# A change to a kernel

A Trainium2 kernel in raw Bass. Each change is traced through the code before it is run; then its result is given, and at the end why.

## The inputs

From the reference program:

~~~python
D_MODEL = 1024
BATCH = 1
SEQ = 1024
DEPTH = 1
DEC_BATCH = 8
DEC_SEQ = 1
PAST_LEN = 8192
PAGE_SIZE = 128
N_MEM = 256
CHUNK = 64
CONV_W = 4
EPS = 1e-6
GDN_HEADS = 8
GDN_DK = 128
GDN_DV = 128
GDN_QK = GDN_HEADS * GDN_DK
GDN_V = GDN_HEADS * GDN_DV
GDN_CONV_CH = 2 * GDN_QK + GDN_V
SSM_DINNER = 2 * D_MODEL
SSM_HEADDIM = 64
SSM_HEADS = SSM_DINNER // SSM_HEADDIM
SSM_GROUPS = 8
SSM_DSTATE = 128
SSM_BC = SSM_GROUPS * SSM_DSTATE
SSM_CONV_CH = SSM_DINNER + 2 * SSM_BC
X_HEADS = 4
X_HEADDIM = D_MODEL // X_HEADS
D_FF = 4 * D_MODEL
IN_SPLITS = (GDN_CONV_CH, GDN_V, GDN_HEADS, GDN_HEADS, SSM_DINNER, SSM_CONV_CH, SSM_HEADS, D_MODEL, D_MODEL)
IN_COLS = GDN_CONV_CH + GDN_V + 2 * GDN_HEADS + SSM_DINNER + SSM_CONV_CH + SSM_HEADS + 2 * D_MODEL
kernel_name = "hybrid_gdn_ssd_memxattn_step"
~~~

The reference program's inputs, by name, type and shape:

~~~text
x_prompt: float32 [1, 1024, 1024]
x_sample: float32 [8, 1, 1024]
mem_prompt: float32 [1, 256, 1024]
state_gdn_conv: float32 [1, 8, 3, 3072]
state_gdn: float32 [1, 8, 8, 128, 128]
state_ssm_conv: float32 [1, 8, 3, 4096]
state_ssm: float32 [1, 8, 32, 64, 128]
cache_mem_k: float32 [1, 8, 256, 4, 256]
cache_mem_v: float32 [1, 8, 256, 4, 256]
g_mix: float32 [1, 1024]
w_in: float32 [1, 1024, 12336]
gdn_conv_w: float32 [1, 4, 3072]
gdn_A_log: float32 [1, 8]
gdn_dt_bias: float32 [1, 8]
gdn_norm_w: float32 [1, 128]
w_gdn_up: float32 [1, 1024, 1024]
ssm_conv_w: float32 [1, 4, 4096]
ssm_conv_b: float32 [1, 4096]
ssm_dt_bias: float32 [1, 32]
ssm_A_log: float32 [1, 32]
ssm_D: float32 [1, 32]
ssm_norm_w: float32 [1, 2048]
w_ssm_up: float32 [1, 2048, 1024]
w_out: float32 [1, 1024, 1024]
g_mem: float32 [1, 1024]
w_mk: float32 [1, 1024, 1024]
w_mv: float32 [1, 1024, 1024]
g_x: float32 [1, 1024]
w_cq: float32 [1, 1024, 1024]
w_co: float32 [1, 1024, 1024]
g_ff: float32 [1, 1024]
w_ff_up: float32 [1, 1024, 4096]
w_ff_down: float32 [1, 4096, 1024]
g_final: float32 [1024]
~~~

## The kernel

This version passes the check below. Parts that the changes do not touch are left out, as marked.

~~~python
from contextlib import ExitStack
import concourse.bass as bass
from concourse import mybir
F32 = mybir.dt.float32
F32R = mybir.dt.float32r
ALU = mybir.AluOpType
ACT = mybir.ActivationFunctionType
AX_X = mybir.AxisListType.X
P = 128
def wait(eng, sem, value):
    if isinstance(value, int) and value <= 0:
        return
    eng.wait_ge(sem, value)
class Banks:
# ... lines 15 to 25 left out
    def bank(self, name):
        return self.place[name][0]
    def before(self, name, it=0):
        b, n = self.place[name]
        return self.base[b] + it * self.per[b] + n
    def after(self, name, it=0):
        b, n = self.place[name]
        return it * self.per[b] + (self.base[b] + n + 1)
# ... lines 34 to 37 left out
class Lane:
    def __init__(self, eng, sem):
        self.eng, self.sem, self.n = eng, sem, 0
    def step(self, ins):
        if ins is self.eng:
            ins.sem_inc(self.sem, 1)
# ... lines 44 to 53 left out
def hybrid_step(nc, io):
    x_prompt, x_sample, mem_prompt = io["x_prompt"], io["x_sample"], io["mem_prompt"]
    T, D = x_prompt.shape[1:]
    NB = x_sample.shape[0]
    NT = T + NB
    KT = D // P
    NC = T // P
    NG = 3
    GW = NT // NG
# ... lines 63 to 68 left out
    SG_N = 8
    HPG = SH_N // SG_N
# ... lines 71 to 85 left out
    with ExitStack() as ctx:
        place = {}
        def sb(name, cols, rows=P):
            place[name] = (nc.sbuf_base + 31) // 32 * 32
            return ctx.enter_context(nc.sbuf_tensor(name, [rows, cols], F32))
        def sem(name):
            return ctx.enter_context(nc.semaphore(name))
        def overlay(name, under, at_, cols):
            return nc.alloc_sbuf_tensor_at(name, [P, cols], F32, offset=place[under] + 4 * at_)[:, :]
        def scratch(name, shape):
            return nc.dram_tensor(name, shape, F32).ap()
        d_xT = scratch("d_xT", [KT, P, NT])
        d_rows = scratch("d_rows", [SH_N + GH_N, T])
        d_gb8 = scratch("d_gb8", [2, GH_N * NB])
        d_mg = scratch("d_mg", [KT, P, NT])
        d_yb = scratch("d_yb", [SDI // P, P, NT])
# ... lines 102 to 107 stand in the diff
        eps = sb("eps", 1)
        mstat, mrn = sb("mstat", 2), sb("mrn", 2)
        VT_N = 5 * KT + SDI // P + 1
        vt = sb("vt", VT_N)
        tables = sb("tables", 7 * P + NB * P + CT_N * 29 + GH_N * 5 * NC + SG_N * 4 * NC * HPG)
# ... lines 113 to 121 left out
        sh = table(SG_N * 4 * NC * HPG)
# ... lines 123 to 138 left out
        cut = [0]
# ... lines 140 to 148 left out
        bank_full = {b: sem(f"bank_full{b}") for b in range(3, 8)}
# ... lines 150 to 182 left out
        mg_ready, mg_stored = sem("mg_ready"), [sem(f"mg_stored{i}") for i in range(2)]
        sp_step = sem("sp_step")
        csb_loaded = [sem(f"csb_loaded{i}") for i in range(3)]
# ... lines 186 to 193 stand in the diff
        scw_ready, shx_ready, shs_ready, sdec_exp, ecs_ready, ml_ready, ssd_ready, yz_ready, yb_ready = (
            sem(n) for n in ("scw_ready", "shx_ready", "shs_ready", "sdec_exp", "ecs_ready", "ml_ready",
                             "ssd_ready", "yz_ready", "yb_ready"))
        y8sq_ready, ysq_ready, yroot_ready, yrn_ready, ys_ready, bc8_ready = (
            sem(n) for n in ("y8sq_ready", "ysq_ready", "yroot_ready", "yrn_ready", "ys_ready", "bc8_ready"))
# ... lines 199 to 209 stand in the diff
        mx_ready, rs_ready, p_ready = (sem(n) for n in ("mx_ready", "rs_ready", "p_ready"))
        kprod_ready, s8_ready, m4_ready, p4_ready = (
# ... lines 212 to 220 left out
        cut[0] = 0
# ... lines 222 to 244 left out
        cut[0] = XH_AT
# ... lines 246 to 248 left out
        cut[0] = 0
# ... lines 250 to 276 left out
        cut[0] = raw_at
# ... lines 278 to 284 left out
        cut[0] = 0
# ... lines 286 to 290 left out
        cut[0] = raw_at
# ... lines 292 to 294 left out
        cut[0] = 0
# ... lines 296 to 302 left out
        xdt, xdd = carve(T * 2), carve(T * 2)
        cbm = carve(T)
        stmp = cbm[:, 0:4 * P]
# ... lines 306 to 315 left out
        bc8 = table(2 * P)[0:NB, :]
# ... lines 317 to 320 left out
        xdts, ysm, y8, sq8, r8, z8 = (table(2 * NB) for _ in range(6))
        assert tcut[0] <= (7 + NB) * P
        cut[0] = 0
        x1 = carve(KT * NT)
        x1v = x1.rearrange("p (k t) -> p k t", k=KT)
        mg = carve(KT * NT)
        mgv = mg.rearrange("p (k t) -> p k t", k=KT)
# ... lines 328 to 345 left out
        MT, XD = M_N // P, D // XH_N
        assert MT == 2 and XD == 2 * P and KT * P == XH_N * XD and NB == 2 * XH_N
        x_scale = float(XD) ** -0.5
        cut[0] = KT * NT
# ... lines 350 to 372 left out
        def part(buf, at_, n):
            at_[0] += n
            return buf[:, at_[0] - n:at_[0]]
        qtok = part(dreg, cut2, D)
# ... lines 377 to 379 left out
        Vtok = part(dreg, cut2, MT * D).rearrange("p (t c) -> p t c", t=MT)
# ... lines 381 to 391 left out
        cut[0] = KT * NT
# ... lines 393 to 398 left out
        gfin = carve(D)
# ... lines 400 to 427 left out
        names += [("od", 5), ("n8", 3), ("to0", 6), ("to1", 7)]
# ... lines 429 to 436 left out
            return sum(n(s) for s in STEPS[:i]), sum(n(s) for s in STEPS[:i + 1])
        snames = [("rw", 3)] + [(n, 3 + (i + 1) % 5) for i, n in enumerate(
# ... lines 439 to 446 stand in the diff
        def sfills(step):
            n = lambda s: SFILL[s.rstrip("0123456789")]
            i = SSTEPS.index(step)
            return sum(n(s) for s in SSTEPS[:i]), sum(n(s) for s in SSTEPS[:i + 1])
        KV_N, MEM_T = 2 * KT, 2 * MT
        KFILL = {"cb": 12, "decode": 28, "norm": 16}
        KSTEPS = ["cb"] + [f"scan{c}" for c in range(NC)] + ["fs", "decode", "norm"]
# ... lines 454 to 456 left out
        assert kfills("norm")[1] == KV_N * KT
        mem_plan = Banks(ssm_plan.next_base(SG_N), ["xst", "xr8", "qt0", "qt1"])
# ... lines 459 to 461 left out
        for m, (h, s) in enumerate(HALVES):
# ... lines 463 to 507 left out
        def cols(ap, c):
            return ap[:, c * P:(c + 1) * P]
        def half(ap, j):
            return ap[:, j * 512:(j + 1) * 512].rearrange("p (c i) -> p c i", c=4)
        def spread(col, n=P):
            return col.unsqueeze(2).broadcast_to([col.shape[0], col.shape[1], n])
# ... lines 514 to 517 left out
        def _(sp):
            def load_slab(base, it, k, src):
                wait(sp, proj_full, 3 * it + 3 * (base + k - 1))
                if not isinstance(it, int):
                    sp.sem_inc(sp_step, 1)
                sp.dma_start(slabv[k % 2], src).then_inc(slab_loaded[k % 2], 16)
            def par(dst, src, loaded=params_loaded):
                sp.dma_start(dst, src).then_inc(loaded, 16)
# ... lines 526 to 553 left out
            for b in range(3, 8):
                sp.wait_ge(bank_taken[b], setup_plan.after([n for n in setup_plan.place if n.startswith("xt")
                                                            and setup_plan.bank(n) == b][-1]))
            sp.dma_start(d_xT.rearrange("k p t -> p k t"), xT).then_inc(stored, 16)
# ... lines 558 to 565 left out
            sp.dma_start(gb8[:, :], d_gb8[0].partition_broadcast(P)).then_inc(params_loaded, 16)
            sp.dma_start(bb8[:, :], d_gb8[1].partition_broadcast(P)).then_inc(params_loaded, 16)
            for kind in ("gdn", "ssm"):
                sp.dma_start(io[f"s_{kind}_conv"][0, :, 0:CW - 2, :], io[f"state_{kind}_conv"][0, :, 1:CW - 1, :]
                             ).then_inc(copies_done, 16)
# ... lines 571 to 600 left out
            def merged_store(j, i):
                sp.wait_ge(mg_ready, j + i + 1)
                sp.sem_inc(sp_step, 1)
                sp.dma_start(d_mg[bass.ds(j + i, 1)].rearrange("o p t -> p (o t)"), mgst[i]).then_inc(mg_stored[i], 16)
# ... lines 605 to 627 left out
            def ssm_slab(g, u):
                col = [g * P + (c_xbc + SDI), g * 2 * P + c_xbc, g * 2 * P + (c_xbc + P),
                       g * P + (c_xbc + SDI + SG_N * P), g * 2 * P + c_z, g * 2 * P + (c_z + P)][u]
# ... lines 631 to 634 left out
            def csb_load(g, q):
                last, group = ("y7", "y3", "y5", "y1")[q], g if q == 3 else g - 1
                if not (isinstance(group, int) and group < 0):
                    sp.wait_ge(bank_full[ssm_plan.bank(last)], ssm_plan.after(last, group))
                    if not isinstance(group, int):
                        sp.sem_inc(sp_step, 1)
                sp.dma_start(mlq[q].rearrange("p (r t) -> p r t", r=HPG),
                             d_rows[bass.ds(HPG * g, HPG), q * 2 * P:(q + 1) * 2 * P].partition_broadcast(P)
# ... lines 643 to 648 stand in the diff
                    sp.sem_inc(sp_step, 1)
                pc, sc = io["p_ssm_conv"][0, 0], io["s_ssm_conv"][0, :, CW - 2, :]
                for a, n, col in ((0, P, SDI), (P, 2 * P, 0), (3 * P, P, SDI + SG_N * P)):
# ... lines 652 to 654 left out
            def stores(g):
                sp.wait_ge(y8sq_ready, g + 1)
                if not isinstance(g, int):
                    sp.sem_inc(sp_step, 1)
# ... lines 659 to 663 left out
                if not isinstance(g, int):
                    sp.sem_inc(sp_step, 1)
# ... lines 666 to 690 left out
            def body(g, first, more, then):
                if not more:
                    sp.wait_ge(proj_full, 3 * W_KV)
                    sp.dma_start(memtok, mem_prompt[0].rearrange("(t p) c -> p t c", p=P)).then_inc(mem_loaded, 16)
                    kv_slab(1)
                row_stores(g)
                if not first:
# ... lines 698 to 701 left out
                ssd_load(g)
                if more:
# ... lines 704 to 719 stand in the diff
                    ssm_slab(g + 2, 1)
            body(0, True, True, True)
            with sp.Fori(1, SG_N - 2) as g:
                body(g, False, True, True)
            body(SG_N - 2, False, True, False)
            body(SG_N - 1, False, False, False)
            def gateb_load(j, i):
                wait(sp, sum_taken, 3 * j + (V_UPB + 3 * (i - 1)))
                if not isinstance(j, int):
                    sp.sem_inc(sp_step, 1)
                sp.dma_start(tgate2[i], d_gateb[bass.ds(j + i, 1)].rearrange("o p t -> p (o t)")
                             ).then_inc(gateb_loaded[i], 16)
            sp.wait_ge(yb_stored, 64 * SG_N // 2)
            for s in range(3, KV_N):
                kv_slab(s)
                if 4 <= s < 4 + KT:
                    sp.dma_start(xnv[:, s - 4, :], d_yb[s - 4]).then_inc(yb_loaded[0], 16)
            def upb_first(m):
                load_slab(W_UPB, 0, m, w_sup[m // 2][:, :, m % 2 * P:(m % 2 + 1) * P])
            upb_first(0)
            upb_first(1)
            stores(SG_N - 1)
            for i, (name, tok) in enumerate((("p_mem_k", Ktok), ("p_mem_v", Vmade))):
                sp.wait_ge(memt_taken, MEM_T * (i + 2))
                sp.dma_start(io[name][0, 0].rearrange("(t p) h d -> p t (h d)", p=P), tok).then_inc(mem_stored, 16)
            sp.drain().then_inc(phase_done, 1)
            sp.wait_ge(phase_done, 20)
            sp.wait_ge(yb_stored, 64 * SG_N)
            sp.wait_ge(mem_stored, 32)
# ... lines 749 to 753 left out
            for i in range(2):
                sp.wait_ge(gateb_stored[i], 16 * KT // 2)
# ... lines 756 to 762 stand in the diff
                    gateb_load(j, i)
                    for u in range(2):
# ... lines 765 to 771 stand in the diff
                for i in range(2):
                    load_slab(W_OUT, j, i, w_out[:, :, bass.ds(j * P + i * P, P)])
            def split_slab(base, it, k, src):
                n = base - W_SPLIT + k
                if isinstance(it, int) and it + n < 2:
# ... lines 777 to 779 left out
                if not isinstance(it, int):
                    sp.sem_inc(sp_step, 1)
                sp.dma_start(slabv[k % 2], src).then_inc(slab_loaded[k % 2], 16)
            def split_slabs(base, w, first=0):
                wv = w.rearrange("(k p) c -> p k c", p=P)
                for pair0 in range(first, 1):
# ... lines 786 to 794 left out
                split_slab(W_CO, 0, i, w_co[:, :, i * P:(i + 1) * P])
            def query_rows(h, s):
# ... lines 797 to 804 stand in the diff
                for name, slot, loaded in (("cache_mem_k", kc[s], kq_loaded[s]), ("cache_mem_v", vc[s], vc_loaded[s])):
                    if slot is kc[s]:
                        sp.wait_ge(s8_ready, 2 * h + s + 1)
                        query_rows(h + 1, s)
                    else:
                        sp.wait_ge(bank_full[attn_plan.bank(f"os_{h}{s}")], attn_plan.after(f"os_{h}{s}"))
                    sp.dma_start(slot, io[name][0, h * 2 + s + 2].rearrange("(t p) h d -> p t (h d)", p=P)
                                 ).then_inc(loaded, 16)
            split_slabs(W_CO, io["w_co"][0], first=1)
            for q in range(FQ_N):
# ... lines 815 to 821 stand in the diff
                if c < NC:
                    sp.dma_start(io["y_prompt"][0, c * P:(c + 1) * P, :], ytok[:, c, :]).then_inc(y_stored, 16)
# ... lines 824 to 826 left out
            sp.wait_ge(mem_stored, 32)
            sp.wait_ge(copies_done, 32)
        @block.tensor
        def _(pe):
            def hand(plan, name, it, mms):
                b = plan.bank(name)
                wait(pe, bank_taken[b], plan.before(name, it))
                for mm in mms(psum[:, b, :]):
                    last = mm
                last.then_inc(bank_full[b], 1)
            def taken(plan, name, it=0):
                pe.wait_ge(bank_taken[plan.bank(name)], plan.after(name, it))
# ... lines 839 to 844 left out
            def across(bank, rn, cs, at=0):
                for c in cs:
                    if c < NC:
                        yield pe.matmul(bank[:, (c % 4) * P:(c % 4 + 1) * P], rn(c).broadcast_to([P, P]), ident[:, :],
                                        start=True, stop=True)
                    else:
                        yield pe.matmul(bank[:, at:at + NB], rn(c).broadcast_to([P, P]), ident[:, P - NB:P],
# ... lines 852 to 885 left out
            for kind, i in X_ORDER:
# ... lines 887 to 893 left out
                for t in range(3 * i, 3 * i + 3):
                    if kind == "xs":
                        pe.wait_ge(x_scaled, t + 1)
                    rows = P if t < NC else NB
# ... lines 898 to 944 left out
            def body(h, more):
# ... lines 946 to 1030 left out
                for c in range(NC):
# ... lines 1032 to 1053 left out
                    if c % 4 == 3:
                        mm.then_inc(bank_full[7], 1)
# ... lines 1056 to 1093 left out
            def bcxz(g, m0, m1):
                project_parts(6 * g, W_SSM, m0, m1, lambda u, n: (proj_taken, 18 * g + (A_SSM + 3 * u + n - 2)),
                              6 * [(xh, xl)])
# ... lines 1097 to 1154 left out
            def body(g, more):
# ... lines 1156 to 1178 left out
                hand(G, "t8", g, lambda bk: (
                    pe.transpose(bk[0:NB, i * P:(i + 1) * P], t[:, T:NT], ident[:, :]) for i, t in enumerate((bT, cT))))
# ... lines 1181 to 1187 left out
                for c in range(NC):
# ... lines 1189 to 1193 left out
                    def outputs(bk, c=c):
                        for r in range(HPG):
                            head = slice(r * HD, (r + 1) * HD)
                            yield pe.matmul(bk[:, head], cols(mlq[c // 2], 2 * r + c % 2),
                                            xdt[:, 2 * P * c:2 * P * (c + 1)][:, head], start=True, stop=True)
# ... lines 1199 to 1203 left out
                        pe.wait_ge(z_ready, 2 * g + 2)
                    if c % 2:
                        hand(G, f"tz{c // 2}", g, lambda bk, c=c: (
# ... lines 1207 to 1233 stand in the diff
                    bcxz(g + 1, a, z - 8)
                else:
                    fill("norm")
                for p in range(4):
                    pe.wait_ge(ys_ready, NC * g + 2 * p + 2)
                    hand(G, f"to{p}", g, lambda bk, p=p: (
                        pe.transpose(cols(bk, i), yt[:, (2 * p + i % 2) * 2 * P + (i // 2) * P:][:, 0:P], ident[:, :])
                        for i in range(4)))
                    if more:
                        bcxz(g + 1, z - 8 + 2 * p, z - 6 + 2 * p)
                pe.wait_ge(y8sq_ready, g + 1)
                hand(G, "n8", g, lambda bk: (
# ... lines 1246 to 1248 left out
            with pe.Fori(1, SG_N - 1) as g:
                body(g, True)
            body(SG_N - 1, False)
# ... lines 1252 to 1256 left out
            for b in range(3, 6):
                pe.wait_ge(bank_taken[b], ssm_plan.next_base(SG_N)[b])
# ... lines 1259 to 1322 left out
            def sample_out(h, s, k0, k1):
# ... lines 1324 to 1334 left out
                if k1 == KT:
                    mm.then_inc(bank_full[G.bank(name)], 1)
# ... lines 1337 to 1353 left out
            for m, (h, s) in enumerate(HALVES):
                before = HALVES[m - 1] if m else None
                pe.wait_ge(p_ready, 2 * h + s + 1)
                for t in range(MT):
                    hand(G, f"pt{t}_{h}{s}", 0, lambda bk, t=t, s=s: (
                        pe.transpose(cols(bk, c), pr[s][:, c, t * P:(t + 1) * P], ident[:, :]) for c in range(4)))
                pe.wait_ge(s8_ready, 2 * h + s + 1)
                hand(G, f"st_{h}{s}", 0, lambda bk, s=s: (
                    pe.transpose(bk[0:XH_N, t * P:(t + 1) * P], s8[s][:, t, :], ident[:, :]) for t in range(MT)))
                if h + 1 < XH_N:
# ... lines 1364 to 1370 stand in the diff
                    hand(G, f"o{k}_{h}{s}", 0, lambda bk, k=k, h=h: (
                        pe.matmul(bk, Vtok[:, t, h * XD + k * P:h * XD + (k + 1) * P], PT[:, t, :],
                                  start=(t == 0), stop=(t == MT - 1)) for t in range(MT)))
                pe.wait_ge(p4_ready, 2 * h + s + 1)
                hand(G, f"pb_{h}{s}", 0, lambda bk, s=s: (
                    pe.matmul(bk[:, t * XH_N:(t + 1) * XH_N], e4[s][0:XH_N, t * P:(t + 1) * P],
                              ident[0:XH_N, 0:XH_N], start=True, stop=True) for t in range(MT)))
# ... lines 1378 to 1380 left out
            def out_before(j, u, n):
                if isinstance(j, int) and j + u == 0 and n == 2:
# ... lines 1383 to 1394 left out
            for q in range(FQ_N):
                base, v0, a0 = W_FU + 2 * KT * q, V_FU + V_Q * q, A_END + A_Q * q
                project_all(base, lambda j, u, n: (sum_taken, v0 - 2 + n) if isinstance(j, int) and j + u == 0 else
# ... lines 1398 to 1400 left out
                project_all(base + KT, lambda j, u, n: (proj_taken, a0 + A_Q - 2 + n) if isinstance(j, int) and j + u == 0 else
# ... lines 1402 to 1410 left out
        def _(act):
            def got(plan, name, it=0):
                b = plan.bank(name)
                act.wait_ge(bank_full[b], plan.after(name, it))
                return psum[:, b, :]
            def move(plan, name, it, dst, src, func=ACT.Copy, **kw):
                act.activation(dst, src(got(plan, name, it)), func, **kw).then_inc(bank_taken[plan.bank(name)], 1)
# ... lines 1418 to 1443 left out
            def high_x(n):
                part = slice(n * GW, (n + 1) * GW)
                act.activation(rounded(xh[:, :, part]), xnv[:, :, part], ACT.Copy).then_inc(xhi_ready, 1)
            def squares_of(i):
                act.wait_ge(x_loaded[i], 16 * 3)
                for t in range(3 * i, 3 * i + 3):
                    rows = P if t < NC else NB
                    act.activation(xjunk[t][0:rows], xload[0:rows, t, :].rearrange("p (k i) -> p k i", k=KT), ACT.Square,
                                   accum_out=stat[0:rows, t:t + 1]).then_inc(sq_ready if t < NC else xs8_ready, 1)
# ... lines 1453 to 1480 left out
            for b in range(3, 8):
                act.wait_ge(bank_taken[b], S0.after([n for n in S0.place if n.startswith("xs") and S0.bank(n) == b][-1]))
# ... lines 1483 to 1489 left out
            act.wait_ge(bank_taken[S0.bank("sc2")], S0.after("sc2"))
# ... lines 1491 to 1508 left out
            act.wait_ge(bank_taken[S0.bank("csr1")], S0.after("csr1"))
# ... lines 1510 to 1517 left out
            act.wait_ge(bank_taken[S0.bank("dtx")], S0.after("dtx"))
# ... lines 1519 to 1528 left out
            def stores(h):
                act.wait_ge(bank_taken[G.bank("su7")], G.after("su7", h))
                act.dma_start(io["p_gdn"][0, 0, bass.ds(h, 1)].rearrange("o k e -> k (o e)"), Sst[0]
                              ).then_inc(S_stored, 16)
                act.wait_ge(bank_taken[G.bank("oo1")], G.after("oo1", h))
# ... lines 1534 to 1551 left out
            def body(h, first, more):
# ... lines 1553 to 1563 left out
                act.wait_ge(bank_taken[G.bank("rw")], G.after("rw", h))
# ... lines 1565 to 1593 left out
                for j in range(2):
                    act.wait_ge(bank_taken[G.bank(f"tq{j}")], G.after(f"tq{j}", h))
# ... lines 1596 to 1620 left out
                act.activation(so8, got(G, "od", h)[:, 0:NB], ACT.Square).then_inc(sq8_ready, 1)
# ... lines 1622 to 1639 left out
            def gates(pair, first, last):
                def outputs_high(part_):
                    act.wait_ge(oa_stored, 16 * GH_N)
                    act.wait_ge(oa_loaded[part_], 16 * 4)
# ... lines 1644 to 1681 left out
            def stanh(g, u):
# ... lines 1683 to 1686 left out
                else:
                    act.wait_ge(proj_taken, 18 * g + (A_SSM + 3 * u + 3))
                    if not (isinstance(g, int) and g == 0):
                        act.wait_ge(bank_full[G.bank("tz3")], G.after("tz3", g - 1))
# ... lines 1691 to 1715 left out
            def memory_squares():
                act.wait_ge(mem_loaded, 16)
# ... lines 1718 to 1748 left out
            def body(g, first, more, then):
# ... lines 1750 to 1800 left out
                act.wait_ge(bank_taken[G.bank("fs")], G.after("fs", g))
# ... lines 1802 to 1809 left out
                for c in range(NC):
                    part_ = yt[:, 2 * P * c:2 * P * (c + 1)]
                    act.activation(part_, part_, ACT.Copy, scale=srn[:, c:c + 1]).then_inc(ys_ready, 1)
# ... lines 1813 to 1825 left out
            for s_ in (ssd_stored, stf_stored):
                act.wait_ge(s_, 32 * SG_N)
            act.wait_ge(yb_stored, 64 * SG_N)
            act.wait_ge(srw_stored, 96 * SG_N)
# ... lines 1830 to 1832 left out
            def residual_tile(k, v0, accs, acc, sq, hi, gain):
                act.wait_ge(sum_taken, v0 + 3 * (k + 1))
                wait(act, xacc_done, accs + k - 1)
                act.activation(acc if k == 0 else sq, x1v[:, k, :], ACT.Square).then_inc(xsq_ready, 1)
# ... lines 1837 to 1852 left out
            for k in range(KT):
                act.wait_ge(sum_taken, V_UPB + 3 * (k + 1))
                high_part(mgh[:, k, :], mgv[:, k, :], oah_ready)
# ... lines 1856 to 1869 left out
            act.wait_ge(mem_stored, 32)
# ... lines 1871 to 1874 left out
                              ).then_inc(vc_loaded[b], 16)
            with act.Fori(1, KT // 2) as pair:
# ... lines 1877 to 1883 stand in the diff
            def weights(h, s):
                act.wait_ge(mx_ready, 2 * h + s + 1)
                for i in range(2):
                    bk = got(G, f"sc{i}_{h}{s}")
# ... lines 1888 to 1895 left out
            for h, s in HALVES:
# ... lines 1897 to 1903 left out
                for k in range(2):
                    part_ = (2 * h + k) * NT + s * 512
                    act.activation(rounded(atB[:, part_:part_ + 512]), got(G, f"o{k}_{h}{s}"), ACT.Copy
# ... lines 1907 to 1940 left out
        def _(dve):
            lane = Lane(dve, dve_step)
            def got(plan, name, it=0):
                b = plan.bank(name)
                dve.wait_ge(bank_full[b], plan.after(name, it))
                return psum[:, b, :]
            def give(plan, name, ins):
                ins.then_inc(bank_taken[plan.bank(name)], 1)
            def taken(plan, name, it=0):
                dve.wait_ge(bank_taken[plan.bank(name)], plan.after(name, it))
            def do(ins):
                lane.step(ins)
                lane.settle()
            def conv_step(y, x, col, i, bias, done):
# ... lines 1955 to 1961 left out
                ins = dve.scalar_tensor_tensor(out=y[:, T:NT], in0=col[:, i:24:3], scalar=col[:, 24 + i:25 + i],
# ... lines 1963 to 1968 left out
            for i in range(3):
# ... lines 1970 to 1975 left out
                for t in range(3 * i, 3 * i + 3):
                    rows = P if t < NC else NB
                    dve.wait_ge(bank_full[S0.bank(f"xt{t}_1")], S0.after(f"xt{t}_1"))
# ... lines 1979 to 1992 left out
            def low_x(n):
                part = slice(n * GW, (n + 1) * GW)
                dve.wait_ge(xhi_ready, n + 1)
                dve.wait_ge(bank_full[S0.bank(f"sc{n}")], S0.after(f"sc{n}"))
# ... lines 1997 to 2030 left out
            dve.sem_inc(dve_to_act, 1)
# ... lines 2032 to 2059 left out
            def mix(h, u):
# ... lines 2061 to 2066 left out
                dve.sem_inc(tanh_used, 1)
# ... lines 2068 to 2083 left out
            def body(h, more):
# ... lines 2085 to 2128 left out
                for j in range(2):
                    bk = got(G, f"kk{j}", h)
                    for i in range(4):
                        c = 4 * j + i
                        ins = dve.scalar_tensor_tensor(out=cols(amat, c), in0=cols(bk, i), scalar=bk2[:, c:c + 1],
# ... lines 2134 to 2150 left out
                def decode_rows(name):
# ... lines 2152 to 2159 left out
                    else:
                        j = int(name[-1])
                        part = sdec[:, j * 512:(j + 1) * 512]
# ... lines 2163 to 2170 left out
                for c in range(NC):
# ... lines 2172 to 2175 left out
                    else:
# ... lines 2177 to 2179 left out
                        ins = dve.scalar_tensor_tensor(out=new, in0=Sst[c % 2], scalar=dch[:, c:c + 1],
# ... lines 2181 to 2195 left out
                dve.tensor_tensor(ov, ov, spread(orec), ALU.mult).then_inc(oscaled, 1)
# ... lines 2197 to 2204 left out
                for j in range(2):
                    bk = got(G, f"to{j}", h)
                    ins = dve.scalar_tensor_tensor(
# ... lines 2208 to 2212 left out
                dve.sem_inc(oa_ready, 1)
# ... lines 2214 to 2224 left out
            def gated(pair, i, first):
# ... lines 2226 to 2234 left out
                dve.sem_inc(mg_ready, 1)
# ... lines 2236 to 2257 left out
            def mix(g, u):
                if u < 4:
# ... lines 2260 to 2263 left out
                    dve.sem_inc(stanh_used, 1)
# ... lines 2265 to 2278 left out
            def body(g, first, more):
# ... lines 2280 to 2308 left out
                for q in range(2):
                    dve.tensor_scalar(y8[:, q * NB:(q + 1) * NB], sconv[1 + q][:, T:NT], shx[:, 17 * q + 16:17 * q + 17],
                                      None, ALU.mult)
                    ins = dve.tensor_tensor(xdts[:, q * NB:(q + 1) * NB], sconv[1 + q][:, T:NT],
# ... lines 2313 to 2326 left out
                dve.sem_inc(bc8_ready, 1)
# ... lines 2328 to 2350 left out
                for c in range(NC):
                    bk = got(G, f"su{c}", g)
# ... lines 2353 to 2355 left out
                    else:
                        taken(G, f"su{c - 1}", g)
                        do(dve.tensor_tensor(new.rearrange("p (r e) -> p r e", r=HPG),
                                             SST[c % 2].rearrange("p (r e) -> p r e", r=HPG),
                                             spread(dch[:, c, :], HD), ALU.mult))
                        ins = dve.tensor_tensor(new, new, bk[:, 0:2 * P], ALU.add)
                    give(G, f"su{c}", ins)
                    bk = got(G, f"y{c}", g)
                    y = yt[:, 2 * P * c:2 * P * (c + 1)]
                    if c:
                        dve.tensor_tensor(ytmp[c % 2].rearrange("p (r e) -> p r e", r=HPG),
                                          bk[:, 2 * P:4 * P].rearrange("p (r e) -> p r e", r=HPG),
                                          spread(ecs[:, HPG * c:HPG * (c + 1)], HD), ALU.mult)
                    ins = dve.tensor_tensor(y, y, bk[:, 0:2 * P], ALU.add)
                    give(G, f"y{c}", ins)
# ... lines 2371 to 2373 left out
                    if c % 2:
                        name = f"tz{c // 2}"
                        pair = yt[:, 2 * P * (c - 1):2 * P * (c + 1)]
                        bk = got(G, name, g)
                        dve.wait_ge(z_ready, 2 * g + 2)
                        give(G, name, dve.tensor_tensor(pair, pair, bk, ALU.mult))
                        taken(G, name, g)
                        dve.sem_inc(yz_ready, 1)
                        if c == 3:
# ... lines 2383 to 2409 stand in the diff
                do(dve.tensor_tensor(y8, y8, z8, ALU.mult))
                dve.tensor_tensor(sq8, y8, y8, ALU.mult).then_inc(y8sq_ready, 1)
                beside("norm")
                for p in range(4):
                    bk = got(G, f"to{p}", g)
# ... lines 2415 to 2417 left out
                    give(G, f"to{p}", ins)
                beside("roots")
                taken(G, "n8", g)
                do(dve.reciprocal(r8[:, NB:2 * NB], r8[:, 0:NB]))
                dve.wait_ge(ysq_ready, NC * g + NC)
                for q in range(2):
                    ins = dve.scalar_tensor_tensor(out=yo8[q], in0=y8[:, q * NB:(q + 1) * NB], scalar=snw[:, q:q + 1],
                                                   in1=r8[:, NB:2 * NB], op0=ALU.mult, op1=ALU.mult)
                do(ins)
                for p in range(4):
                    taken(G, f"to{p}", g)
                dve.sem_inc(yb_ready, 1)
                beside("end")
            body(0, True, True)
            with dve.Fori(1, SG_N - 1) as g:
                body(g, False, True)
            body(SG_N - 1, False, False)
# ... lines 2435 to 2440 left out
            def mixed(j, i):
                first = isinstance(j, int) and j == 0
                for n in range(3):
                    if first:
# ... lines 2445 to 2450 left out
                    bank = n + 3 * i if first else n
                    lane.step(dve.scalar_tensor_tensor(out=tsum[:, c], in0=tgate2[i][:, c], scalar=1.0,
                                                       in1=psum[:, bank, 0:GW], op0=ALU.add, op1=ALU.mult))
                    lane.settle()
                    dst = mg[:, bass.ds(j * NT + (i * NT + n * GW), GW)]
# ... lines 2456 to 2462 stand in the diff
            mixed(0, 1)
            with dve.Fori(1, KT // 2 - 1) as pair:
# ... lines 2465 to 2470 left out
            def low_merged(k):
                low_part(mgl[:, k, :], mgv[:, k, :], mgh[:, k, :], oah_ready, KT + k + 1, oal_ready)
            for k in range(KT - 1):
# ... lines 2474 to 2480 stand in the diff
                low = xlow0 if gain == v_x else xlowv
                dve.wait_ge(xsq_ready, done // (KT - 1) * KT + k + 1)
# ... lines 2483 to 2485 left out
                if hi is not None:
# ... lines 2487 to 2489 left out
                    dve.scalar_tensor_tensor(out=rounded(low[:, k, :]), in0=x1v[:, k, :],
# ... lines 2491 to 2507 left out
            bk = got(G, "xr8")
            dve.wait_ge(proj_taken, A_END)
            q8 = qT.rearrange("p (k t) -> p k t", k=KT)[:, :, T:NT]
            give(G, "xr8", dve.tensor_tensor(q8, q8, per_chunk(bk[:, 0:NB], KT), ALU.mult))
            taken(G, "xr8")
            dve.sem_inc(q8s_ready, 1)
# ... lines 2514 to 2550 left out
            def low_output(h, s):
                for k in range(2):
                    bk = got(G, f"o{k}_{h}{s}")
                    dve.wait_ge(ohi_ready, 4 * h + 2 * s + k + 1)
                    part_ = slice((2 * h + k) * NT + s * 512, (2 * h + k) * NT + s * 512 + 512)
# ... lines 2556 to 2601 left out
            for q in range(FQ_N):
# ... lines 2603 to 2620 left out
                else:
                    for k in range(KT):
                        added(k, W_FU + 2 * KT * q + KT)
                        if k:
                            residual_tile(k - 1, 2 * (KT - 1), xnv[:, 0, :], xnv[:, 1 + (k - 1) % 2, :], None, 0)
# ... lines 2626 to 2632 stand in the diff
                    give(G, f"y{c}_{j}", dve.scalar_tensor_tensor(
                        out=ytok[:, c, j * 512:(j + 1) * 512], in0=bk, scalar=xrn[:, c:c + 1],
                        in1=gfin[:, j * 512:(j + 1) * 512], op0=ALU.mult, op1=ALU.mult))
                taken(G, f"y{c}_1")
                dve.sem_inc(yt_ready, 1)
        @block.gpsimd
        def _(pool):
            lane = Lane(pool, pool_step)
            def do(ins):
                lane.step(ins)
                lane.settle()
# ... lines 2644 to 2648 left out
            pool.affine_select(out=ident[:, :], in_=ones[:, :], pattern=[[-1, P]], compare_op=ALU.is_equal,
# ... lines 2650 to 2675 left out
            pool.sem_inc(consts_ready, 1)
# ... lines 2677 to 2685 left out
            def body(h, more):
# ... lines 2687 to 2695 left out
                for j in range(2):
                    pool.wait_ge(bank_taken[G.bank(f"kk{j}")], G.after(f"kk{j}", h))
                for S in range(4):
                    if S == 2:
                        pool.wait_ge(bank_full[G.bank("y1")], G.after("y1", h))
                        pool.wait_ge(x0_ready, 2 * h + 2)
                    elif S > 2:
                        pool.wait_ge(bank_full[G.bank("p1_1")], G.after("p1_1", h))
# ... lines 2704 to 2714 left out
                pool.tensor_tensor(sdv, sdv, spread(hs8[:, 0:NB]), ALU.mult).then_inc(sd_ready, 1)
# ... lines 2716 to 2734 left out
            def body(g, more, then):
# ... lines 2736 to 2741 left out
                for q in range(2):
                    sv = ssd[:, q * NB * P:(q + 1) * NB * P].rearrange("p (b n) -> p b n", b=NB)
                    ins = pool.tensor_tensor(sv, sv, spread(shx[:, 17 * q + NB:17 * q + 2 * NB]), ALU.mult)
# ... lines 2745 to 2824 left out
    arrays, io = {}, {}
    for name in INPUTS:
        arrays[f"in_{name}_dram"] = a = np.ascontiguousarray(inputs[name])
        io[name] = nc.dram_tensor(f"in_{name}_dram", a.shape, mybir.dt.from_np(a.dtype), kind="ExternalInput").ap()
    outs = output_shapes(inputs)
    for i, (name, shape) in enumerate(outs.items()):
        io[name] = nc.dram_tensor(f"out_{i}_dram", shape, F32, kind="ExternalOutput").ap()
# ... lines 2832 to 2834 left out
~~~

## The check

Each version is built for the chip and then run in the instruction-level simulator with its race detector on. The run must end, and the outputs must be finite and agree with the reference within bounds. A version can fail by a data race, a semaphore race, a deadlock, NaN or inf, wrong values, a read of memory that it has not written, or a refusal by the build. The simulator fills memory that was never written with NaN and refuses most reads of bytes that still belong to an earlier tile. The race detector takes semaphore waits and drains, with what follows from them, as order. Queue order serves between TensorE's matmuls and transposes, except in the row-tile case below; on another engine it does not order a compute instruction's write after an earlier compute instruction's read, whatever the distance. It also counts as data races, when nothing orders them, two engines on one PSUM bank and 32-partition quadrant, reads included; two matmuls from different row tiles of one tiling mode into one bank and quadrant; and two Pool instructions in which different Q7 cores both read or both write the same 16 partitions, the cores being counted from each operand's start partition. A wait on an engine's compute instruction covers its earlier compute instructions. Most reads of SBUF or PSUM bytes last written under another tensor's name are refused, padding included.

## Change 1, to the kernel above

~~~diff
--- before.py
+++ after.py
@@ -102,6 +102,7 @@
         d_oa = scratch("d_oa", [GH_N, P, NT])
         d_gateb = scratch("d_gateb", [KT, P, NT])
         d_q8 = scratch("d_q8", [NB, D])
+        d_bc8 = scratch("d_bc8", [SG_N, 2, NB, P])
         ident = sb("ident", P)
         ones = sb("ones", P)
         triu = sb("triu", P)
@@ -186,8 +187,8 @@
         ssd_loaded, ssd_stored, stf_stored, srw_stored, yb_stored = (
             sem(n) for n in ("ssd_loaded", "ssd_stored", "stf_stored", "srw_stored", "yb_stored"))
         yb_loaded = [sem(f"yb_loaded{i}") for i in range(5)]
-        mg_loaded, x1_loaded = sem("mg_loaded"), sem("x1_loaded")
-        vtok_loaded = sem("vtok_loaded")
+        x1_vtok_loaded, mg_gfin_loaded = sem("x1_vtok_loaded"), sem("mg_gfin_loaded")
+        b8_loaded, c8_loaded = sem("b8_loaded"), sem("c8_loaded")
         ztanh_ready, relu_ready = sem("ztanh_ready"), sem("relu_ready")
         sconv_done, sx_ready, z_ready, stanh_ready, stanh_used = (
             sem(n) for n in ("sconv_done", "sx_ready", "z_ready", "stanh_ready", "stanh_used"))
@@ -199,11 +200,10 @@
         x_used = sem("x_used")
         memsq_ready, mroot_ready, memtok_scaled, memt_full, memt_taken = (
             sem(n) for n in ("memsq_ready", "mroot_ready", "memtok_scaled", "memt_full", "memt_taken"))
-        mem_loaded, mem_stored, copies_done, gfin_loaded = (
-            sem(n) for n in ("mem_loaded", "mem_stored", "copies_done", "gfin_loaded"))
+        mem_loaded, mem_stored, copies_done = (sem(n) for n in ("mem_loaded", "mem_stored", "copies_done"))
         kq_loaded = [sem(f"kq_loaded{i}") for i in range(2)]
         vc_loaded = [sem(f"vc_loaded{i}") for i in range(2)]
-        q8_stored = sem("q8_stored")
+        rows8_stored = sem("rows8_stored")
         xsq_ready, xacc_done, xh_ready, xl_ready = (sem(n) for n in ("xsq_ready", "xacc_done", "xh_ready", "xl_ready"))
         xrn_ready, mrn_ready, q8s_ready, hsq_ready = (
             sem(n) for n in ("xrn_ready", "mrn_ready", "q8s_ready", "hsq_ready"))
@@ -439,8 +439,7 @@
             ("tb0", "tb1", "tx0", "tx1", "tx2", "tx3", "t8", "cb0", "cb1"))]
         for c in range(NC):
             snames += [(f"su{c}", 5 + c % 2), (f"y{c}", 3 + c % 2)] + ([(f"tz{c // 2}", 7)] if c % 2 else [])
-        snames += [("fs", 7)] + [(f"{n}{j}", 3 + 2 * i + j) for i, n in enumerate(("bb", "cc")) for j in range(2)] \
-            + [("n8", 7)] + [(f"to{p}", 3 + p) for p in range(4)]
+        snames += [("fs", 7), ("n8", 7)] + [(f"to{p}", 3 + p) for p in range(4)]
         ssm_plan = Banks(gdn_plan.next_base(GH_N), snames)
         SFILL = {"rw": 8, "tb": 8, "tx": 16, "cb": 24, "scan": 8, "fs": 8, "decode": 0, "norm": 16}
         SSTEPS = ["rw", "tb", "tx", "cb"] + [f"scan{c}" for c in range(NC)] + ["fs", "decode", "norm"]
@@ -643,6 +642,21 @@
                              ).then_inc(csb_loaded[q % 3], 16)
             s_in = io["state_ssm"][0].rearrange("b (i r) p n -> (r p) i b n", r=2)
             s_out = io["s_ssm"][0].rearrange("b (i r) p n -> (r p) i b n", r=2)
+            def sample_rows_store(g):
+                sp.wait_ge(bc8_ready, g + 1)
+                if not isinstance(g, int):
+                    sp.sem_inc(sp_step, 1)
+                sp.dma_start(d_bc8[bass.ds(g, 1)].rearrange("g o b n -> (g b) o n"),
+                             bc8.rearrange("b (o n) -> b o n", o=2)).then_inc(rows8_stored, 16)
+            def sample_rows_load(g, part_, loaded):
+                last = f"y{4 * part_ + 3}"
+                sp.wait_ge(bank_full[ssm_plan.bank(last)], ssm_plan.after(last, g))
+                sp.wait_ge(rows8_stored, 16 * g + 16)
+                if not isinstance(g, int):
+                    sp.sem_inc(sp_step, 1)
+                sp.dma_start(xdt[:, part_ * T:(part_ + 1) * T].rearrange("p (b n) -> p b n", b=NB),
+                             d_bc8[bass.ds(g, 1), part_].rearrange("g b n -> (g b) n").partition_broadcast(P)
+                             ).then_inc(loaded, 16)
             def row_stores(g):
                 sp.wait_ge(bank_taken[ssm_plan.bank("rw")], ssm_plan.after("rw", g))
                 if not isinstance(g, int):
@@ -704,16 +718,20 @@
                     ssm_slab(g + 1, 3)
                 if not more:
                     kv_slab(2)
+                sample_rows_store(g)
                 csb_load(g, 3)
                 if more:
                     ssm_slab(g + 1, 4)
                     ssm_slab(g + 1, 5)
                     csb_load(g + 1, 1)
+                sample_rows_load(g, 0, b8_loaded)
+                if more:
                     csb_load(g + 1, 2)
                 if then:
                     ssm_slab(g + 2, 0)
                 elif more:
                     kv_slab(0)
+                sample_rows_load(g, 1, c8_loaded)
                 if more:
                     csb_load(g + 1, 0)
                 if then:
@@ -756,7 +774,7 @@
                 sp.dma_start(tgate2[i], d_gateb[i]).then_inc(gateb_loaded[i], 16)
             for i in range(2):
                 sp.wait_ge(mg_stored[i], 16 * KT // 2)
-            sp.dma_start(mgv, d_mg.rearrange("k p t -> p k t")).then_inc(mg_loaded, 16)
+            sp.dma_start(mgv, d_mg.rearrange("k p t -> p k t")).then_inc(mg_gfin_loaded, 16)
             with sp.Fori(1, KT // 2) as pair:
                 j = pair * 2
                 for i in range(2):
@@ -765,7 +783,7 @@
                         upb_slab(j, i, u)
             w_out = io["w_out"][0].rearrange("(k p) c -> p k c", p=P)
             load_slab(W_OUT, 0, 0, w_out[:, :, 0:P])
-            sp.dma_start(x1v, d_xT.rearrange("k p t -> p k t")).then_inc(x1_loaded, 16)
+            sp.dma_start(x1v, d_xT.rearrange("k p t -> p k t")).then_inc(x1_vtok_loaded, 16)
             load_slab(W_OUT, 0, 1, w_out[:, :, P:2 * P])
             with sp.Fori(1, KT // 2) as pair:
                 j = pair * 2
@@ -797,8 +815,8 @@
                 sp.dma_start(qrep[s], d_q8[2 * h + s, :].partition_broadcast(P)).then_inc(kq_loaded[s], 16)
             for j in range(2):
                 sp.wait_ge(bank_taken[mem_plan.bank(f"qt{j}")], mem_plan.after(f"qt{j}"))
-            sp.dma_start(d_q8, qtok[0:NB, :]).then_inc(q8_stored, 16)
-            sp.wait_ge(q8_stored, 16)
+            sp.dma_start(d_q8, qtok[0:NB, :]).then_inc(rows8_stored, 16)
+            sp.wait_ge(rows8_stored, 16 * SG_N + 16)
             query_rows(0, 0)
             query_rows(0, 1)
             for h, s in HALVES[:-2]:
@@ -815,7 +833,7 @@
                 part_ = slice(q * KT * P, (q + 1) * KT * P)
                 split_slabs(W_FU + 2 * KT * q, io["w_ff_up"][0][:, part_])
                 if q == 0:
-                    sp.dma_start(gfin, io["g_final"].partition_broadcast(P)).then_inc(gfin_loaded, 16)
+                    sp.dma_start(gfin, io["g_final"].partition_broadcast(P)).then_inc(mg_gfin_loaded, 16)
                 split_slabs(W_FU + 2 * KT * q + KT, io["w_ff_down"][0][part_, :])
             for c in range(NC + 1):
                 sp.wait_ge(yt_ready, c + 1)
@@ -1207,27 +1225,18 @@
                             pe.transpose(cols(bk, i), cols(zs[i % 2], c - 1 + i // 2), ident[:, :]) for i in range(4)))
                     if c < NC - 1:
                         fill(f"scan{c}")
-                def spread_rows(part_, j):
-                    hand(G, f"{('bb', 'cc')[part_]}{j}", g, lambda bk: (
-                        pe.matmul(cols(bk, i), ident[0:NB, 4 * j + i:4 * j + i + 1].broadcast_to([NB, P]),
-                                  bc8[:, part_ * P:(part_ + 1) * P], start=True, stop=True) for i in range(4)))
                 def final_state():
                     taken(G, "su7", g)
                     hand(G, "fs", g, lambda bk: (
                         pe.transpose(bk[:, i * P:(i + 1) * P], cols(SST[0], i), ident[:, :]) for i in range(2)))
-                pe.wait_ge(bc8_ready, g + 1)
                 if more:
                     first = sfills(f"scan{NC - 1}")[0]
-                    for i in range(4):
-                        spread_rows(i // 2, i % 2)
-                        bcxz(g + 1, first + 4 * i, first + 4 * i + 4)
+                    bcxz(g + 1, first, first + 16)
                     final_state()
                 else:
                     fill(f"scan{NC - 1}")
                     final_state()
                     fill("fs")
-                    for i in range(4):
-                        spread_rows(i // 2, i % 2)
                     fill("decode")
                 a, z = sfills("norm")
                 if more:
@@ -1364,7 +1373,7 @@
                     scores(h + 1, s, before)
                 taken(G, f"pt0_{h}{s}")
                 taken(G, f"pt1_{h}{s}")
-                pe.wait_ge(vtok_loaded, 16)
+                pe.wait_ge(x1_vtok_loaded, 32)
                 for k in range(2):
                     if h + 1 == XH_N:
                         sample_out(*before, 4 * k, 4 * k + 4)
@@ -1877,7 +1886,7 @@
                 j = pair * 2
                 for i in range(2):
                     queries(j, i)
-            act.dma_start(Vtok, io["p_mem_v"][0, 0].rearrange("(t p) h d -> p t (h d)", p=P)).then_inc(vtok_loaded, 16)
+            act.dma_start(Vtok, io["p_mem_v"][0, 0].rearrange("(t p) h d -> p t (h d)", p=P)).then_inc(x1_vtok_loaded, 16)
             for j in range(2):
                 move(G, f"qt{j}", 0, qtok[0:NB, j * 512:(j + 1) * 512], lambda bk: bk[0:NB, :])
             G = attn_plan
@@ -2383,27 +2392,22 @@
                             weights(3)
                     beside(f"scan{c}")
                 dve.wait_ge(ssd_ready, g + 1)
-                def last_read(name, q, ins):
-                    if q == 0:
-                        do(ins)
-                    else:
-                        give(G, name, ins)
-                        taken(G, name, g)
+                dve.wait_ge(b8_loaded, 16 * g + 16)
                 for j in range(2):
-                    bk = got(G, f"bb{j}", g).rearrange("p (b n) -> p b n", b=4)
+                    rows = xdt[:, 512 * j:512 * (j + 1)].rearrange("p (b n) -> p b n", b=4)
                     for q in range(2):
                         part = ssd[:, (q * NB + 4 * j) * P:(q * NB + 4 * j + 4) * P]
-                        last_read(f"bb{j}", q, dve.tensor_tensor(
-                            stmp.rearrange("p (b n) -> p b n", b=4), bk,
-                            spread(xdts[:, q * NB + 4 * j:q * NB + 4 * j + 4]), ALU.mult))
+                        do(dve.tensor_tensor(stmp.rearrange("p (b n) -> p b n", b=4), rows,
+                                             spread(xdts[:, q * NB + 4 * j:q * NB + 4 * j + 4]), ALU.mult))
                         do(dve.tensor_tensor(part, part, stmp, ALU.add))
                 dve.wait_ge(yroot_ready, g + 1)
                 dve.reciprocal(srn, ssq).then_inc(yrn_ready, 1)
+                dve.wait_ge(c8_loaded, 16 * g + 16)
                 for j in range(2):
-                    bk = got(G, f"cc{j}", g)
+                    rows = xdt[:, T + 512 * j:T + 512 * (j + 1)]
                     for q in range(2):
                         part = ssd[:, (q * NB + 4 * j) * P:(q * NB + 4 * j + 4) * P]
-                        last_read(f"cc{j}", q, dve.tensor_tensor(stmp, part, bk, ALU.mult))
+                        do(dve.tensor_tensor(stmp, part, rows, ALU.mult))
                         do(dve.tensor_reduce(ysm[:, q * NB + 4 * j:q * NB + 4 * j + 4],
                                              stmp.rearrange("p (b n) -> p b n", b=4), AX_X, ALU.add))
                 do(dve.tensor_tensor(y8, y8, ysm, ALU.add))
@@ -2456,7 +2460,7 @@
                     dve.tensor_tensor(dst, dst, tsum[:, c], ALU.add).then_inc(sum_taken, 1)
             for k in range(KT):
                 low_part(ybl[1][:, k, :], yraw[1][:, k, :], ybh[1][:, k, :], xhi_ready, NG + k + 1, xlo_ready)
-            dve.wait_ge(mg_loaded, 16)
+            dve.wait_ge(mg_gfin_loaded, 16)
             mixed(0, 0)
             for k in range(KT):
                 low_part(ybl[0][:, k, :], xnv[:, k, :], ybh[0][:, k, :], xhi_ready, NG + KT + k + 1, xlo_ready)
@@ -2474,7 +2478,7 @@
                 low_merged(k)
             mixed(KT - 2, 1)
             low_merged(KT - 1)
-            dve.wait_ge(x1_loaded, 16)
+            dve.wait_ge(x1_vtok_loaded, 16)
             lane.restart()
             G = mem_plan
             def residual_tile(k, done, acc, sq, hi, gain):
@@ -2626,7 +2630,7 @@
                     residual_tile(KT - 1, 2 * (KT - 1), xnv[:, 0, :], xnv[:, 1 + (KT - 1) % 2, :], None, 0)
             taken(G, "zst")
             do(dve.reciprocal(xrn, xstat))
-            dve.wait_ge(gfin_loaded, 16)
+            dve.wait_ge(mg_gfin_loaded, 32)
             for c in range(NC + 1):
                 for j in range(2):
                     bk = got(G, f"y{c}_{j}")
~~~

### Trace

**Step 1. Hunks in order.**
- New DRAM scratch `d_bc8` [8, 2, 8, 128].
- Semaphores: `mg_loaded`, `x1_loaded`, `vtok_loaded`, `gfin_loaded`, `q8_stored` go. `x1_vtok_loaded`, `mg_gfin_loaded`, `b8_loaded`, `c8_loaded`, `rows8_stored` come. Five for five.
- `snames` loses `bb0/1` and `cc0/1` (banks 3 to 6).
- SP gets `sample_rows_store` (bc8 to DRAM) and `sample_rows_load` (DRAM broadcast into half of `xdt`).
- SP `body` calls the store before `csb_load(g, 3)`, and the two loads later.
- The mg, x1, q8 and gfin DMAs use the merged semaphores.
- PE drops `spread_rows` and its `bc8_ready` wait. Fills 112..128 are issued in one go.
- PE waits `x1_vtok_loaded` 32; ACT's Vtok load increments it.
- DVE reads rows from `xdt` instead of PSUM, and waits `b8_loaded` and `c8_loaded`.
- DVE waits for mg 16, x1 16 and gfin 32.

**Step 2. `x1_vtok_loaded`.** Could the Vtok increments satisfy DVE's wait for 16? ACT issues Vtok after its queries and its `residual_tile`, which waits `sum_taken` for x1 sums that DVE makes after its own wait. The wait at 16 is therefore past before Vtok starts. PE's 32 needs both loads.

**Step 3. `mg_gfin_loaded`.** SP issues gfin inside the FFN slabs, after the attention loop. That follows mg's consumption by `mixed(0, 0)` through several semaphores. The 16 and then 32 hold.

**Step 4. `rows8_stored`.** Store g brings it to 16g+16. SP itself waits for 16g+16 in `sample_rows_load(g, 0, ...)` before it can reach store g+1, so two stores never overlap. After eight groups it stands at 128; the q8 wait is 16*8+16 = 144. The DRAM read after write is covered by a full completion count, as the Trainium skill's DMA page asks.

**Step 5. Shapes and `bc8` reuse.** `xdt` has 2048 columns; each half is T = 1024 = 8*128, matching `d_bc8[g, part]` broadcast to 128 partitions. DVE reads b rows 0..3 in columns 0..511 and 4..7 in 512..1023, which is right. Can `bc8` be rewritten in g+1 while the store reads it? DVE passes `b8_loaded >= 16*g + 16` in group g, which follows the completed store, and DVE signals `bc8_ready`, so its next fill is ordered if DVE writes it (the writes are left out).

**Step 6. `xdt` overwritten too early?** Printed PE reads are `xdt[:, 2 * P * c:2 * P * (c + 1)]` in `y{c}`. Half 0 covers c = 0..3 and its load waits for y3; half 1 covers c = 4..7 and waits for y7. MATMULs complete in program order, so the earlier y's are covered. The writer of `xdt` in the next group is left out.

**Step 7. SP order for g = 0..6.** `sfills`: rw 0..8, tb 8..16, tx 16..32, cb 32..56, scan0 56..64, up to scan7 112..120, fs 120..128, norm 128..144. That is 144 = 6 slabs of 24.
- SP's order is slab 3, the store, csb 3 (y1), slab 4 (slab 2 finished, unit 72), slab 5 (unit 96), csb 1 (y3), load 0 (y3), csb 2 (y5), slab (g+2, 0) (unit 120), load 1 (y7).
- The store needs `bc8_ready`, which comes from t8, handed before cb, so it does not hold up slab 4.
- Load 1 needs unit 120 first. The old cc0 was also handed after unit 120 (112 + 4 + 4), so DVE's wait for c8 demands no more projection progress than before.

A middle group such as g = 3 runs.

**Step 8. SP order for the last group, g = 7, `more` false.** SP runs `kv_slab(1)`, `row_stores`, the loads, `kv_slab(2)`, store(7), `csb_load(7, 3)` (waits y1), `sample_rows_load(7, 0)` (waits y3), `sample_rows_load(7, 1)` (waits y7). Only after `body` returns does it reach `sp.wait_ge(yb_stored, 64 * SG_N // 2)` and `for s in range(3, KV_N): kv_slab(s)`. So `kv_slab(3)` is now issued only after y7 of the last group. Previously the last body-internal wait was y1.

**Step 9. When does PE need kv slab 3?** PE in group 7 does `if c < NC - 1: fill(f"scan{c}")` after each y. `KV_N = 2 * KT` = 16, and `assert kfills("norm")[1] == KV_N * KT` gives 128 units, so 8 per slab. `KFILL` gives cb 12, decode 28, norm 16, together 56. The nine steps not listed (scan0..scan7, fs) share 72, which is 8 each if uniform; the definition of `kfills` (454 to 456) is left out.
- cb: units 0..12, slabs 0 and 1.
- scan0: 12..20, slabs 1 and 2.
- scan1: 20..28, slab 2 until 24, then slab 3.

This fits the earlier code exactly: slabs 0, 1 and 2 were in hand, slab 3 followed SP's wait for y1, and y1 precedes the scan1 fill.

**Step 10. The cycle.** PE hands y1, enters fill scan1 and at unit 24 needs slab 3. SP is at `sample_rows_load(7, 0)`, waiting on `bank_full` for y3, which PE issues only after fills scan1 and scan2. Could another queue issue slab 3? `kv_slab` calls appear only on SP: 0 in body 6, 1 and 2 in body 7, 3 upward after it. Could slab 3's buffer already hold valid data? With two buffers (`slabv[k % 2]`), `slab_loaded` for slab 3 has no increment without that DMA. Would another split of the 72 escape? For y7 to come first, scan0..scan6 would have to total at most 12 units, leaving 60 or more for scan7 and fs; even y3 alone needs scan0..scan2 at most 12. That is unlikely beside `SFILL`'s 8 per scan.

**Step 11. Remaining places.** Removing `bb/cc` also removes their bank hand-offs; `n8` and `to{p}` keep counted places, and `Banks` recomputes bases. `do` on the DVE products orders `stmp` reuse as before. The operands are SBUF fp32 with at most three dims, legal for VectorE. The merged fill `bcxz(g + 1, first, first + 16)` covers the same units 112..128.

**Step 12. Weighing.** The semaphore merges, the DRAM round trip and groups 0 to 6 close. In group 7 the two loads put waits for y3 and y7 ahead of `kv_slab(3)` on SP, while PE needs that slab before y3. The wait cycle does not depend on timing. The residual doubt is the unseen fill table. The forecast is a deadlock in the last SSM group.

Verdict before the run: it deadlocks (chance of passing: 10 in 100).

### Result

The version deadlocked.

~~~text
DeadlockException: Deadlock detected!
simulate(): machine quiescent with 17 timeline(s) still parked — deadlock:
  core 0 I-14189: parked on SemWait { wait: SyncWait { sync_type: semaphore, id: 102, ant_name: Some("proj_full"), wait_mode: sem_ge_imm, wait_value: Some(324), wait_reg: None }, receive_overhead_ns: 8 }
  core 0 I-17044: parked on SemWait { wait: SyncWait { sync_type: semaphore, id: 106, ant_name: Some("bank_full5"), wait_mode: sem_ge_imm, wait_value: Some(191), wait_reg: None }, receive_overhead_ns: 11 }
  core 0 I-18664: parked on SemWait { wait: SyncWait { sync_type: semaphore, id: 114, ant_name: Some("phase_done"), wait_mode: sem_ge_imm, wait_value: Some(20), wait_reg: None }, receive_overhead_ns: 8 }
[cut]
~~~

## Trying a fix

Step 10 found this cycle: SP waits for y3 in group 7 before issuing `kv_slab(3)`, which PE needs first. The printed waits, `proj_full` 324, `bank_full5` 191 and `phase_done` 20, likely belong to ACT, DVE and Pool stranded behind PE; the cut hides SP and PE.

~~~diff
--- before.py
+++ after.py
@@ -725,6 +725,6 @@
                     ssm_slab(g + 1, 5)
                     csb_load(g + 1, 1)
-                sample_rows_load(g, 0, b8_loaded)
                 if more:
+                    sample_rows_load(g, 0, b8_loaded)
                     csb_load(g + 1, 2)
                 if then:
@@ -732,6 +732,6 @@
                 elif more:
                     kv_slab(0)
-                sample_rows_load(g, 1, c8_loaded)
                 if more:
+                    sample_rows_load(g, 1, c8_loaded)
                     csb_load(g + 1, 0)
                 if then:
@@ -753,4 +753,7 @@
                 if 4 <= s < 4 + KT:
                     sp.dma_start(xnv[:, s - 4, :], d_yb[s - 4]).then_inc(yb_loaded[0], 16)
+                if s == 10:
+                    sample_rows_load(SG_N - 1, 0, b8_loaded)
+                    sample_rows_load(SG_N - 1, 1, c8_loaded)
             def upb_first(m):
                 load_slab(W_UPB, 0, m, w_sup[m // 2][:, :, m % 2 * P:(m % 2 + 1) * P])
~~~

Cb, the scans and fs end at unit 84, while slabs 0 to 10 cover 88, so y7 needs no later slab. Slab 10 waits only for unit 72, which the old code reached before its row spreads. Groups 0 to 6 keep their order. The remaining risk is a hidden race or reuse of `xdt` in left-out lines, now that its halves are live longer; it looks modest. Chance of passing: 81 in 100.

The patched version passed the check.

The run confirms that the reordered loads clear the deadlock and that no race hid behind it; the patched version was not run on a chip. The patch cures the fault and keeps the DRAM round trip in all eight groups. In group 7 it gives up the early load of half 0, which now queues behind slab 10. "Slab 10 waits only for unit 72" rests on the left-out `kv_slab`, read like `load_slab`.

## Why change 1 failed

The rule comes from the code: SP issues its queue in order, so a wait placed ahead of a slab load must be one that PE can satisfy without that slab. Before the change, y1 was the last scan hand-off that SP awaited inside `body` in group 7, and `bb` and `cc` went through PSUM with no SP wait. A chip would hang too (not run): the Trainium skill's page on debugging hangs lists unsatisfiable semaphore waits as a cause.

The trace in hindsight. Steps 8 to 10 decided it, and they hold: the y3 wait stands in front of `kv_slab(3)`, needed at unit 24. Recounted: 12 + 28 + 16 = 56, 128 - 56 = 72, nine steps of 8 if even, and then 68 units before y7. Step 9's even split rests on the left-out `kfills`; Step 10 bounded that doubt with "at most 12 units". The patched version passes with only the places of the two loads changed, which bears the cause out. Steps 5 and 6 left open the writers of `bc8` and `xdt`; the patched version keeps those accesses and passes.

To carry over. When a change adds waits to an engine's queue that also issues weight slabs, follow the first and last trips separately: in the last group, check that the wait's producer does not need a slab queued behind it.
